# Transformer block: latent attention, convolution, gating and pooling branches, and MLP

A Trainium2 kernel in Tile, and a series of changes to it. Each change is traced through the code, then its result is given.

The kernel runs one block over 256 tokens in two row tiles of 128, with model width 2048. TensorE multiplies operands split into a high and a low part and accumulates in PSUM tiles of two tags, `bank` and `aux`, with four one-bank slots each; ScalarE and VectorE evacuate them. Generators driven by `tick()` and `until` place the work of the branches, norms and evacuations between the matmuls, and names in `done` mark what has been issued. The MLP handles its hidden width in four quarters, and `eight_sums` forms most of the down-projection from partly Winograd-style products that are gathered in `acc[0]` and `acc[1]`. The scheduler derives the waits for data from the tile accesses in code order, and `issue_after` adds an issue order only.

## The inputs

The reference program's inputs, by name, type and shape:

~~~text
x: float32 [1, 256, 2048]
positions: int32 [1, 256]
pre_mix_g: float32 [1, 2048]
w_in: float32 [1, 2048, 11840]
pool_w: float32 [1, 4, 128, 128]
pool_scale: float32 [1, 512]
pool_proj: float32 [1, 512, 2048]
conv_w: float32 [1, 31, 512]
conv_b: float32 [1, 512]
conv_norm_g: float32 [1, 512]
conv_norm_b: float32 [1, 512]
conv_proj: float32 [1, 512, 2048]
sgu_norm_g: float32 [1, 512]
sgu_norm_b: float32 [1, 512]
sgu_w: float32 [1, 4, 128, 128]
sgu_b: float32 [1, 4, 128]
sgu_proj: float32 [1, 512, 2048]
q_norm_g: float32 [1, 512]
w_uq: float32 [1, 512, 1536]
kv_norm_g: float32 [1, 512]
w_ukv: float32 [1, 512, 2048]
attn_proj: float32 [1, 1024, 2048]
w_out: float32 [1, 2048, 2048]
post_mix_g: float32 [1, 2048]
pre_mlp_g: float32 [1, 2048]
w_up: float32 [1, 2048, 8192]
w_down: float32 [1, 8192, 2048]
post_mlp_g: float32 [1, 2048]
~~~

## The kernel

This version passes the check below. Parts that the changes do not touch are left out, as marked.

~~~python
from contextlib import ExitStack
import numpy as np
import concourse.bass as bass
import concourse.tile as tile
from concourse import mybir
from concourse._compat import with_exitstack
F32 = mybir.dt.float32
F32R = mybir.dt.float32r
I32 = mybir.dt.int32
AF = mybir.ActivationFunctionType
ALU = mybir.AluOpType
AX = mybir.AxisListType
P = 128
S = 256
NT = S // P
D = 2048
KD = D // P
D_FF = 4 * D
HEADS = 8
EPS = 1e-6
CW = 31
POOL_WINDOWS = (2, 4, 8, 16)
FMAX = 3.4028234663852886e38
PC = 2048
CONSTS = P + 32 + 6 * 4 + 4 * CW
HC = 1024
NQ = 4
KQ = D_FF // NQ // P
GELU_C = 0.7978845608028654
QK_SCALE = 192 ** -0.5
TWO_PI = 6.283185307179586
SEVEN = (0, 2, 4, 6)
SEVEN_G = (1, 3, 5)
def _parts(x, n):
    out = []
    for _ in range(n - 1):
        m, e = np.frexp(x)
        c = float(np.ldexp(np.trunc(np.ldexp(m, 11)), int(e) - 11))
        out.append(c)
        x -= c
    out.append(float(np.float32(x)))
    return out
class Tasks:
    def __init__(self):
        self.now, self.live = 0, []
    def spawn(self, gen):
        self.live.append([self.now, gen])
    def tick(self):
        self.now += 1
        for t in list(self.live):
            if t[0] <= self.now:
                try:
                    t[0] = self.now + next(t[1])
                except StopIteration:
                    self.live.remove(t)
    def until(self, done):
        while not done():
            self.tick()
@with_exitstack
def trunk(ctx: ExitStack, tc: tile.TileContext, t: dict):
    nc = tc.nc
    V, A, G, T = nc.vector, nc.scalar, nc.gpsimd, nc.tensor
    cst = ctx.enter_context(tc.tile_pool(name="cst", bufs=1))
    wp = ctx.enter_context(tc.tile_pool(name="wp", bufs=1))
    big = ctx.enter_context(tc.tile_pool(name="big", bufs=1))
    sm = ctx.enter_context(tc.tile_pool(name="sm", bufs=2))
    pp = ctx.enter_context(tc.tile_pool(name="pp", bufs=4, space=bass.MemoryType.PSUM))
# ... lines 68 to 70 left out
    def w1(name):
        return sm.tile([P, S], F32, tag="w1", name=name, bufs=6)
    def w2(name):
        return sm.tile([P, 512], F32, tag="w2", name=name, bufs=5)
    def bank(name):
        return pp.tile([P, 512], F32, tag="bank", name=name)
    def aux(name):
        return pp.tile([P, 512], F32, tag="aux", name=name)
    def split(src, hi, lo):
        a = A.copy(hi, src)
        return a, V.tensor_tensor(lo, src, hi.bitcast(F32), ALU.subtract)
    def w_items():
        def plain(src, lo=0, hi=None):
            for i in range(lo, src.shape[0] if hi is None else hi):
                yield src[i], PC, HC
# ... lines 86 to 126 left out
    def seven(raw):
        b4 = raw.rearrange("p (a b n) -> p a b n", a=2, b=2)
        def first():
            V.tensor_tensor(b4[:, :, 0], b4[:, 1], b4[:, :, 0], ALU.subtract)
        def second():
            V.tensor_tensor(b4[:, 1, 1], b4[:, 1, 1], b4[:, 0, 0], ALU.subtract)
            V.tensor_tensor(b4[:, 0, 1], b4[:, 0, 1], b4[:, 1, 1], ALU.subtract)
        return [(b4[:, 0], first), (b4[:, 1, 1], second), (b4[:, :, 0], None), (b4[:, :, 1], None)]
    def w_emit():
        if not pending:
# ... lines 137 to 140 left out
            raw = wp.tile([P, PC], F32, tag="raw", name="raw", bufs=3)
# ... lines 142 to 158 left out
        hi = wp.tile([P, HC], F32R, tag="hi", name="hi", bufs=4)
        lo = wp.tile([P, HC], F32R, tag="lo", name="lo", bufs=4)
# ... lines 161 to 168 left out
        return True
    def w_get(ahead=3):
        while len(ready) <= ahead and w_emit():
            pass
        return ready.pop(0)
    def mm_tok(o, xs, k, tk, w, off, ncol, first, last):
        hi, lo = w
        xh = xs[:, k, 0, tk * P:(tk + 1) * P]
        xl = xs[:, k, 1, tk * P:(tk + 1) * P]
        wh, wl = hi[:, off:off + ncol], lo[:, off:off + ncol]
        T.matmul(o, xh, wh, start=first, stop=False)
        T.matmul(o, xh, wl, start=False, stop=False)
        T.matmul(o, xl, wh, start=False, stop=last)
    def mm_nat(banks, xs, k, w, off, ncol, first, last):
        for tk in range(NT):
            mm_tok(banks[tk][:, :ncol], xs, k, tk, w, off, ncol, first, last)
    def wide(ps, xs, k, w, off, first, last):
        T.matmul(ps, w[0][:, off:off + P], xs[:, k].rearrange("p a s -> p (a s)"), start=first, stop=last)
    def narrow(ps, xs, k, w, off):
        T.matmul(ps[:, :S], w[1][:, off:off + P], xs[:, k, 0], start=False, stop=False)
    def chunk_nat(banks, xs, nk):
        for k in range(0, nk, 2):
            w = w_get()
            for j in range(2):
                mm_nat(banks, xs, k + j, w, j * 512, 512, k + j == 0, k + j == nk - 1)
            tick()
    def block_tr(ps, xs):
        w = w_get()
        for j in range(8):
# ... lines 198 to 207 left out
    def join(out, ps):
        r = w1("jn")
        A.copy(r, ps[:, S:])
        V.tensor_tensor(out, ps[:, :S], r, ALU.add)
    def small(name, n=1):
        return cst.tile([P, n], F32, name=name)
    mhalf = cst.tile([P, NT], F32, name="mhalf")
    G.memset(mhalf, -0.5)
    def rsqrt(out, var, n, root=None):
        u = w1("nw")[:, :n]
        if root is None:
            G.tensor_tensor(out, var, mhalf[:, :n], ALU.pow)
        else:
            V.reciprocal(out, root)
        if n == 1:
            V.scalar_tensor_tensor(u, out, var, out, ALU.mult, ALU.mult)
        else:
            V.tensor_tensor(u, out, out, ALU.mult)
            V.tensor_tensor(u, u, var, ALU.mult)
        V.tensor_scalar(u, u, -0.5, 1.5, ALU.mult, ALU.add)
        V.tensor_tensor(out, out, u, ALU.mult)
    def cols_of(widths):
        o = 0
        for w in widths:
            yield slice(o, o + w)
            o += w
    g_in = small("g_in", KD)
    warm = small("warm", NT)
    hx = big.tile([P, KD, NT, S], F32R, tag="A", name="hx")
    xT = big.tile([P, KD, S], F32, tag="B", name="xT")
# ... lines 238 to 240 left out
    ones = cst.tile([P, P], F32, name="ones")
# ... lines 242 to 246 left out
    def add_square(k):
        sq = sq2 if k == 0 else w2("xsq").rearrange("p (a s) -> p a s", a=2)
        with tc.issue_after(newest[0]):
            A.activation(sq, xT[:, k:k + 2], AF.Square)
        if k:
            with tc.issue_after(newest[1]):
                V.tensor_tensor(sq2, sq2, sq, ALU.add)
    consts = cst.tile([P, CONSTS], F32, name="consts")
# ... lines 255 to 257 left out
    pos = cst.tile([P, NT], I32, name="pos")
# ... lines 259 to 276 left out
    amask = cst.tile([P, 3, P], F32, name="amask")
# ... lines 278 to 282 left out
    br = bp.enter_context(tc.tile_pool(name="br", bufs=1))
    def t4(name):
        return br.tile([P, 1024], F32, tag="t4", name=name, bufs=6)
    def x8(name):
        return br.tile([P, 4, 2, S], F32R, tag="x8", name=name, bufs=3)
    def x16(name):
        return br.tile([P, 8, 2, S], F32R, tag="x16", name=name)
    rstd = small("rstd", NT)
    rrow = cst.tile([P, S], F32, name="rrow")
    sin = cst.tile([P, NT, 32], F32, name="sin")
    cos = cst.tile([P, NT, 32], F32, name="cos")
    aw = big.tile([P, 8192], F32, tag="B", name="aw")
# ... lines 295 to 300 left out
    cqx, ckvx = lat[:, :4], lat[:, 4:]
    def part_of(zs, cn=None):
        cn = cn or t4("cn")
        for i in range(NT):
            for ps, o, w in zs[i]:
                A.activation(cn[:, i * 512 + o:i * 512 + o + w], ps[:, :w], AF.Copy, scale=rstd[:, i:i + 1])
        return cn
    def latent(zs, xs, gain, name, cn=None):
        st = small(f"st_{name}", NT)
        cn = part_of(zs, cn)
        yield 0
        for i in range(NT):
            A.activation(w2("sq"), cn[:, i * 512:(i + 1) * 512], AF.Square, accum_out=st[:, i:i + 1])
        V.tensor_scalar(st, st, 1.0 / 512, EPS, ALU.mult, ALU.add)
        r2 = small(f"r2_{name}", NT)
        rsqrt(r2, st, NT)
        for i in range(NT):
            c = cn[:, i * 512:(i + 1) * 512]
            V.tensor_scalar(c, c, r2[:, i:i + 1], None, ALU.mult)
        yield 3
        for c in range(4):
            tp = aux("tp")
            for i in range(NT):
                T.transpose(tp[:, i * P:(i + 1) * P], cn[:, i * 512 + c * P:i * 512 + (c + 1) * P], ident)
            A.activation(xs[:, c, 0], tp[:, :S], AF.Copy, scale=gain[:, c:c + 1])
            V.scalar_tensor_tensor(xs[:, c, 1], tp[:, :S], gain[:, c:c + 1], xs[:, c, 0].bitcast(F32),
                                   ALU.mult, ALU.subtract)
            yield 1
        done.add(name)
    def spread(out, v):
        for i in range(NT):
            V.tensor_scalar(out[:, i * P:(i + 1) * P], ident, 0.0, v[:, i:i + 1], ALU.mult, ALU.add)
    half = []
    def setup():
        for k in range(KD - 6, KD, 2):
            add_square(k)
        V.tensor_tensor(sq2[:, 0], sq2[:, 0], sq2[:, 1], ALU.add)
        yield 2
        ps = aux("xs")
        for i in range(NT):
            T.matmul(ps[:, i:i + 1], sq2[:, 0, i * P:(i + 1) * P], ones[:, :1], start=True, stop=True)
        yield 1
        ss = small("ss", NT)
        V.tensor_scalar(ss, ps[:, :NT], 512.0 / D, EPS, ALU.mult, ALU.add)
        rsqrt(rstd, ss, NT)
        rep = w1("rep")
        spread(rep, rstd)
        yield 0
        spawn(latent([[(zq[i], 0, 512)] for i in range(NT)], cqx, qg, "cq"))
        half.append(part_of([[(zkv[i][0], 0, 288)] for i in range(NT)]))
        yield 0
        ps = aux("rb_ps")
        for i in range(NT):
            T.matmul(ps[:, i * P:(i + 1) * P], rep[:, i * P:(i + 1) * P], ident, start=True, stop=True)
        V.tensor_copy(rrow, ps[:, :S])
        posf = small("posf", NT)
        V.tensor_copy(posf, pos)
        ang = w1("ang")[:, :64].rearrange("p (a b) -> p a b", a=NT)
        for i in range(NT):
            V.tensor_scalar(ang[:, i], invf, posf[:, i:i + 1], None, ALU.mult)
        rnd = w1("rnd")[:, :64].rearrange("p (a b) -> p a b", a=NT)
        MAGIC = 12582912.0
        for step in (TWO_PI * 4096, TWO_PI):
            V.tensor_scalar(rnd, ang, 1.0 / step, None, ALU.mult)
            V.tensor_scalar(rnd, rnd, MAGIC, MAGIC, ALU.add, ALU.subtract)
            for c in _parts(step, 4):
                V.scalar_tensor_tensor(ang, rnd, -c, ang, ALU.mult, ALU.add)
            yield 1
        PI = 3.1415925
        V.tensor_scalar(ang, ang, PI, -PI, ALU.min, ALU.max)
        V.tensor_scalar(rnd, ang, -1.0, None, ALU.mult)
        V.tensor_tensor(rnd, rnd, ang, ALU.max)
        V.tensor_scalar(rnd, rnd, -1.0, 1.5707963267948966, ALU.mult, ALU.add)
        A.activation(sin, ang, AF.Sin)
        A.activation(cos, rnd, AF.Sin)
        done.add("setup")
    spawn(setup())
    k = 0
    for step in (3, 3, 3, 3, 2, 2):
        w = w_get()
        for j in range(step):
            mm_nat([z[1] for z in zkv], hx, k, w, j * 288, 288, k == 0, k == KD - 1)
            k += 1
        tick()
    until(lambda: "setup" in done)
    def rope_key():
        krn = w1("krn").rearrange("p (a b) -> p a b", a=NT)
        krt = w1("krt")[:, :P].rearrange("p (a b) -> p a b", a=4)
        for i in range(NT):
            src = zkv[i][1][:, 224:288]
            x1, x2 = src[:, :32], src[:, 32:]
            ci, si = cos[:, i], sin[:, i]
            for j, (a, b) in enumerate(((x1, ci), (x2, si), (x2, ci), (x1, si))):
                V.scalar_tensor_tensor(krt[:, j], a, rstd[:, i:i + 1], b, ALU.mult, ALU.mult)
            for h in range(2):
                V.tensor_tensor(krn[:, i, h * 64:h * 64 + 32], krt[:, 0], krt[:, 1], ALU.subtract)
                V.tensor_tensor(krn[:, i, h * 64 + 32:h * 64 + 64], krt[:, 2], krt[:, 3], ALU.add)
        yield 3
        tp = aux("tpk")
        for i in range(NT):
            T.transpose(tp[:, i * P:(i + 1) * P], krn[:, i], ident)
        yield 1
        for a in range(2):
            r = slice(a * 64, a * 64 + 64)
            V.tensor_copy(kr[r, a], tp[r, :S])
            G.memset(kr[64 - a * 64:P - a * 64, a], 0.0)
        done.add("kr")
    spawn(rope_key())
    spawn(latent([[(zkv[i][1], 288, 224)] for i in range(NT)], ckvx, kvg, "ckv", half[0]))
    glu = t4("glu").rearrange("p (b s) -> p b s", b=4)
    cy = t4("cy").rearrange("p (b s) -> p b s", b=4)
    cx = x8("cx")
    rate = [1]
    def conv_glu(b, pa, pg):
        a, g = w1("cva"), w1("cvg")
        for o, ps in ((g, pg), (a, pa)):
            join(o, ps)
            V.tensor_tensor(o, o, rrow, ALU.mult)
        yield 1
        A.activation(g, g, AF.Sigmoid)
        V.tensor_tensor(glu[:, b], a, g, ALU.mult)
        done.add(f"glu{b}")
    def conv():
        n = 0
        for b in range(4):
            while f"glu{b}" not in done:
                yield 1
            for w in range(CW):
                c = cw[:, b, CW - 1 - w:CW - w]
                with tc.issue_after(newest[1]):
                    if w == 0:
                        V.tensor_scalar(cy[:, b], glu[:, b], c, cb[:, b:b + 1], ALU.mult, ALU.add)
                    else:
                        y = cy[:, b, w:]
                        V.scalar_tensor_tensor(y, glu[:, b, :S - w], c, y, ALU.mult, ALU.add)
# ... lines 436 to 439 left out
        yield 1
        ps = aux("cm")
        for b in range(4):
            T.matmul(ps[:, :S], ones, cy[:, b], start=b == 0, stop=b == 3)
# ... lines 444 to 476 left out
    for b in range(4):
# ... lines 478 to 480 left out
        spawn(conv_glu(b, *ps))
    def heads_tr(xs, dst):
        for i in range(2):
            ws = [w_get(), w_get(2)]
# ... lines 485 to 530 left out
    def head(h):
# ... lines 532 to 539 left out
        st = sm.tile([P, 16], F32, tag="hst", name="hst", bufs=3)
# ... lines 541 to 562 left out
    def heads():
        yield 2
        for h in range(HEADS):
            spawn(head(h))
            yield 3
    until(lambda: {"kr", "qr"} <= done)
    spawn(heads())
    def gelu2(dst, x):
        a = t4("ge")
        A.activation(a, x, AF.Square)
        yield 1
        V.tensor_scalar(a, a, 0.044715, 1.0, ALU.mult, ALU.add)
        V.tensor_tensor(a, a, x, ALU.mult)
        A.activation(a, a, AF.Tanh, scale=GELU_C)
        yield 1
        V.scalar_tensor_tensor(dst, a, 1.0, x, ALU.add, ALU.mult)
# ... lines 579 to 615 left out
    def sgu_mix():
        yield 1
        yield from gelu2(su, su)
        while "sv" not in done:
            yield 1
        yield 1
        for g in range(4):
            ps = aux("sgp")
            for n in range(NT):
                T.matmul(ps[:, n * P:(n + 1) * P], sv[:, n * 512 + g * P:n * 512 + (g + 1) * P], sguw[:, g],
                         start=True, stop=True)
            yield 1
            w = w1("sgt")
            V.tensor_tensor(w.rearrange("p (n s) -> p n s", n=NT), ps[:, :S].rearrange("p (n s) -> p n s", n=NT),
                            sgub[:, g].unsqueeze(1).broadcast_to([P, NT, P]), ALU.add)
            V.scalar_tensor_tensor(w, w, 0.5, su[:, g * S:(g + 1) * S], ALU.mult, ALU.mult)
            split(w, sgx[:, g, 0], sgx[:, g, 1])
        done.add("sgu")
    for b in range(4):
        ps = bank("su")
        block_tr(ps, hx)
        c = su[:, b * S:(b + 1) * S]
        join(c, ps)
        V.tensor_tensor(c, c, rrow, ALU.mult)
    spawn(sgu_mix())
    px = x8("px")
    def pool(zp):
        pa = t4("pa")
        for i in range(NT):
            A.activation(pa[:, i * 512:(i + 1) * 512], zp[i], AF.Copy, scale=rstd[:, i:i + 1])
        poolw = w2("poolw").rearrange("p (g s) -> p g s", g=4)
        G.dma_start(poolw, t["pool_w"])
        for h in range(2):
# ... lines 649 to 651 left out
            for g in range(2 * h, 2 * h + 2):
                ps = aux("pg")
                T.matmul(ps[:, :S], pa[:, g * P:(g + 1) * P], band[:, g % 2, 0], start=True, stop=False)
                T.matmul(ps[:, P:S], pa[:, 512 + g * P:512 + (g + 1) * P], band[:, g % 2, 1, P:],
                         start=False, stop=True)
                yield 1
                w = w1("pgt")
                V.tensor_copy(w, ps[:, :S])
                yield 2
                ps = aux("pw")
                T.matmul(ps[:, :S], poolw[:, g], w, start=True, stop=True)
                yield 1
                A.activation(px[:, g, 0], ps[:, :S], AF.Copy, scale=pscale[:, g:g + 1])
                V.scalar_tensor_tensor(px[:, g, 1], ps[:, :S], pscale[:, g:g + 1], px[:, g, 0].bitcast(F32),
                                       ALU.mult, ALU.subtract)
        done.add("pool")
    zp = [bank(f"zp{i}") for i in range(NT)]
    chunk_nat(zp, hx, KD)
    spawn(pool(zp))
    rate[0] = 3
    M1, M7, M5, M6, M2, M4, M3, M8 = range(8)
    S1, S3, S2, S4 = range(4)
    def sums(ue, uo):
        s = w2("s")
        s1, s3, s_2, s4 = (s[:, o * P:(o + 1) * P] for o in range(4))
        V.tensor_tensor(s1, ue[:, P:], uo[:, P:], ALU.add)
        V.tensor_tensor(s3, ue[:, :P], ue[:, P:], ALU.subtract)
        V.tensor_tensor(s_2, s1, ue[:, :P], ALU.subtract)
        V.tensor_tensor(s4, uo[:, :P], s_2, ALU.subtract)
        return s
    def eight_sums(xs, sx, which, evac):
        def row(k, i):
            return tuple(xs[:, k, a, i * P:(i + 1) * P] for a in range(2))
        def products():
            for p in range(8):
                a11, a21, a12, a22 = row(2 * p, 0), row(2 * p, 1), row(2 * p + 1, 0), row(2 * p + 1, 1)
                if p in which:
                    u1, u3, u2, u4 = (sx(which.index(p), o) for o in range(4))
                    yield (M1, a11, 0), (M2, a12, 512)
                    yield (M3, u4, 0),
                    yield (M7, u3, 512), (M5, u1, 0)
                    yield (M4, a22, 0), (M6, u2, 512)
                else:
                    yield (M2, a11, 0), (M2, a12, 512), (M4, a21, 0), (M4, a22, 512)
                    yield (M3, a11, 0), (M3, a12, 512), (M8, a21, 0), (M8, a22, 512)
        pieces = list(products())
        left = [sum(m[0] == b for piece in pieces for m in piece) for b in range(8)]
        ps = [None] * 8
        for piece in pieces:
            hi, lo = w_get()
            due, late[:] = list(late), []
            for b, (xh, xl), off in piece:
                first = ps[b] is None
                if first:
                    ps[b] = (bank if b < 4 else aux)("sum")
                left[b] -= 1
                wh, wl = hi[:, off:off + 512], lo[:, off:off + 512]
                T.matmul(ps[b], xh, wh, start=first, stop=False)
                T.matmul(ps[b], xh, wl, start=False, stop=False)
                T.matmul(ps[b], xl, wh, start=False, stop=not left[b])
                if not left[b]:
                    late.append(lambda b=b: evac(b, ps))
            for e in due:
                e()
            tick()
    late = []
    def settle():
        for e in late:
            e()
        late.clear()
    mx = []
    def merge(j, acc):
        yield 2
        for c in range(0, 4, 2):
            tp = aux("tpm")
            for e in range(2):
                for i in range(NT):
                    T.transpose(tp[:, e * S + i * P:e * S + (i + 1) * P],
                                acc[:, i, (c + e) * P:(c + e + 1) * P], ident)
            k = j * 4 + c
            tv = tp.rearrange("p (e s) -> p e s", e=2)
            split(tv, mx[0][:, k:k + 2, 0], mx[0][:, k:k + 2, 1])
            yield 1
        done.add(f"mx{j}")
    sh9 = cst.tile([P, 2, P], F32R, name="sh9")
    def sh(i, o):
        if o == S4:
            return tuple(hx[:, 2 * SEVEN_G[i], a, P:] for a in range(2))
        n = i * 3 + o
        if n == 8:
            return sh9[:, 0], sh9[:, 1]
        return tuple(mx[0][:, 12 + n // 2, n % 2, a * P:(a + 1) * P] for a in range(2))
    def hx_sums():
        mx.append(big.tile([P, KD, 2, S], F32R, tag="B", name="mx"))
        for i, p in enumerate(SEVEN_G):
            u = w2("hxu").rearrange("p (e s) -> p e s", e=2)
            V.tensor_tensor(u, hx[:, 2 * p:2 * p + 2, 0].bitcast(F32), hx[:, 2 * p:2 * p + 2, 1].bitcast(F32), ALU.add)
            s = sums(u[:, 0], u[:, 1])
            yield 1
            for o in range(4):
                split(s[:, o * P:(o + 1) * P], *sh(i, o))
            yield 1
        done.add("sh")
    order = ((ox, {f"head{h}" for h in range(HEADS)}, 8), (sgx, {"sgu"}, 4), (px, {"pool"}, 4), (cx, {"conv"}, 4))
    def t4n(name):
        return t4(name).rearrange("p (a n) -> p a n", a=NT)
    for j in range(4):
        acc = None
        gts = [None] * 4
        for n, (xs, need, nk) in enumerate(order):
            if j == 0:
                zg = [bank(f"zg{i}") for i in range(NT)]
                chunk_nat(zg, hx, KD)
                gts[n] = t4n("gt")
# ... lines 766 to 811 left out
    spawn(merge(3, last))
    def tok_group(ps, xs, k0, tk, ws, first, last):
        n = 2 * len(ws)
        for j in range(n):
            mm_tok(ps, xs, k0 + j, tk, ws[j // 2], (j % 2) * 512, 512, first and j == 0, last and j == n - 1)
    def row_gain(name):
        g = mp.tile([P, D], F32, tag="rg", name="rg", bufs=2)
        G.dma_start(g, t[name].partition_broadcast(P))
        return g
    def total(parts, n, name):
        pre = small(name + "p")
        V.tensor_reduce(pre, parts[:, :n - 1], AX.X, ALU.add)
        V.tensor_scalar(pre, pre, 1.0 / D, EPS, ALU.mult, ALU.add)
        def rest(beside=None):
            o = small(name)
            root = small(name + "s")
            A.activation(root, parts[:, n - 1:n], AF.Sqrt, scale=1.0 / D, bias=pre)
            var = small(name + "v")
            v = V.scalar_tensor_tensor(var, parts[:, n - 1:n], 1.0 / D, pre, ALU.mult, ALU.add)
            if beside:
                with tc.issue_after(v.ins):
                    beside()
            rsqrt(o, var, 1, root)
            return o
        return rest
    def cols(c):
        return slice(c * 512, (c + 1) * 512)
    st = [small(f"ost{i}", 4) for i in range(NT)]
    A.activation(warm, ident[:, :NT], AF.Sqrt)
    r1 = [None] * NT
    for c in range(4):
        ps = [bank(f"o{i}") for i in range(NT)]
        for k in range(0, KD if c < 3 else 8, 2):
            if c == 0 and k == 12:
# ... lines 846 to 848 left out
                mp = ctx.enter_context(tc.tile_pool(name="mp", bufs=1))
                oo = mp.tile([P, NT, D], F32, tag="oo", name="oo")
                og = mp.tile([P, NT, D], F32, tag="og", name="og")
                xg = mp.tile([P, NT, D], F32, tag="xg", name="xg")
# ... lines 853 to 859 left out
        def square_o(i):
            A.activation(w2("sq"), ps[i], AF.Square, accum_out=st[i][:, c:c + 1])
        def gain_o(i):
            V.tensor_tensor(oo[:, i, cols(c)], ps[i], pmg[:, cols(c)], ALU.mult)
# ... lines 864 to 874 left out
    h2 = big.tile([P, KD, 2, S], F32R, tag="A", name="h2")
    rest = [total(st[i], 4, f"r1{i}") for i in range(NT)]
    hn = {}
    def first_norm(i):
        square_o(i)
        V.tensor_tensor(og[:, i, cols(3)], ps[i], pg, ALU.mult)
        r1[i] = rest[i]()
    def hn_part(i, c):
        hn[i, c] = w2("hn")
        V.scalar_tensor_tensor(hn[i, c], og[:, i, cols(c)], r1[i], xg[:, i, cols(c)], ALU.mult, ALU.add)
    def h2_part(i, c):
        tp = aux("tph")
        for e in range(4):
            T.transpose(tp[:, e * P:(e + 1) * P], hn[i, c][:, e * P:(e + 1) * P], ident)
        s = slice(i * P, (i + 1) * P)
        split(tp.rearrange("p (e s) -> p e s", e=4), h2[:, c * 4:c * 4 + 4, 0, s], h2[:, c * 4:c * 4 + 4, 1, s])
# ... lines 891 to 906 left out
    hn_part(1, 1)
    wu.append(w_get(0))
    tok_group(zu[0], h2, 4, 0, wu[2:3], False, False)
    h2_part(1, 0)
    tok_group(zu[0], h2, 6, 0, wu[3:], False, False)
    h2_part(1, 1)
    hn_part(0, 2)
    hn_part(0, 3)
    tok_group(zu[1], h2, 0, 1, wu[:2], True, False)
    h2_part(0, 2)
    wv = [w_get(0)]
    tok_group(zu[1], h2, 4, 1, wu[2:], False, False)
    h2_part(0, 3)
    hn_part(1, 2)
    wv.append(w_get(0))
    hn_part(1, 3)
    tok_group(zu[0], h2, 8, 0, wv, False, False)
    h2_part(1, 2)
    tok_group(zu[1], h2, 8, 1, wv, False, False)
    wv = [w_get(0), w_get(0)]
    h2_part(1, 3)
    tok_group(zu[0], h2, 12, 0, wv, False, True)
    tok_group(zu[1], h2, 12, 1, wv, False, True)
    for i in range(NT):
        gain_o(i)
    st2 = [small(f"st2{i}", 4) for i in range(NT)]
    r2sq = [small(f"r2sq{i}") for i in range(NT)]
    def second_norm():
        G.dma_start(xr, t["x"].rearrange("(a p) d -> p a d", p=P))
        yield 6
        for i in range(NT):
            for c in range(4):
                V.scalar_tensor_tensor(xr[:, i, cols(c)], oo[:, i, cols(c)], r1[i], xr[:, i, cols(c)],
                                       ALU.mult, ALU.add)
                A.activation(w2("sq"), xr[:, i, cols(c)], AF.Square, accum_out=st2[i][:, c:c + 1])
                yield 1
            r = total(st2[i], 4, f"r2{i}")()
            V.tensor_tensor(r2sq[i], r, r, ALU.mult)
        G.dma_start(kept, xr)
        done.add("r2")
    def keep_sums(p, ue, uo):
        i = SEVEN.index(p)
        split(sums(ue, uo), sx[:, i, 0], sx[:, i, 1])
    def first_hidden(fx):
        u = []
        for i in range(NT):
            a = w2("u0")
            A.activation(a, zu[i], AF.Relu)
            A.activation(a, a, AF.Square)
            u.append(a)
        yield 2
        for c in range(0, 4, 2):
            tp = aux("tpu")
            for e in range(2):
                for i in range(NT):
                    T.transpose(tp[:, e * S + i * P:e * S + (i + 1) * P], u[i][:, (c + e) * P:(c + e + 1) * P], ident)
            split(tp.rearrange("p (e s) -> p e s", e=2), fx[:, c:c + 2, 0], fx[:, c:c + 2, 1])
            if c // 2 in SEVEN:
                uc = w2("uc")
                A.copy(uc, tp)
                keep_sums(c // 2, uc[:, :S], uc[:, S:])
            yield 1
        done.add("u0")
    stage = [mp.tile([P, PC], F32, tag="rg", name="stage", bufs=2) for _ in range(2)]
    dr = ctx.enter_context(tc.tile_pool(name="dr", bufs=1, space=bass.MemoryType.DRAM))
    kept = dr.tile([P, NT, D], F32, name="kept")
    xr = mp.tile([P, NT, D], F32, tag="og", name="xr")
    sx = mp.tile([P, len(SEVEN), 2, 512], F32R, tag="xg", name="sx")
    fst = [small(f"fst{i}", 4 + i) for i in range(NT)]
    acc = [None, None]
    def sx_at(i, o):
        return tuple(sx[:, i, a, o * P:(o + 1) * P] for a in range(2))
    def combine(h):
        def add(a, b):
            with tc.issue_after(newest[1]):
                V.tensor_tensor(acc[h][:, a], acc[h][:, a], acc[h][:, b], ALU.add)
        yield 10
        add(M2, M1)
        add(M1, M6)
        yield 1
        add(M7, M1)
        add(M4, M7)
        yield 1
        add(M1, M5)
        add(M3, M1)
        yield 1
        add(M7, M5)
        add(M8, M7)
        done.add(("sum", h))
    def row_at(i, c):
        return acc[c // 2][:, (M2, M3, M4, M8)[i * 2 + c % 2]]
    def square_f(i, c):
        A.activation(w2("sq"), row_at(i, c), AF.Square, scale=r2sq[i], accum_out=fst[i][:, c:c + 1])
    for q in range(NQ):
        fx = big.tile([P, KQ, 2, S], F32R, tag="B", name="fx")
        if q == 0:
            spawn(first_hidden(fx))
            spawn(second_norm())
        if q == NQ - 1:
            spawn(combine(1))
        ue = None
        for b in range(4 if q == 0 else 0, KQ):
            ps = bank("up")
            block_tr(ps, h2)
            u = w1("u")
            join(u, ps)
            V.scalar_tensor_tensor(u, u, 0.0, u, ALU.max, ALU.mult)
            split(u, fx[:, b, 0], fx[:, b, 1])
            if b // 2 in SEVEN:
                if b % 2:
                    keep_sums(b // 2, ue, u)
                ue = u
            if q == NQ - 1 and b == 3:
                spawn(combine(0))
        until(lambda: q < NQ - 1 or {("sum", 0), ("sum", 1)} <= done)
        until(lambda: {"u0", "r2"} <= done)
        if q == 0:
            acc[0] = mp.tile([P, 8, 512], F32, tag="oo", name="acc0")
            acc[1] = mp.tile([P, 8, 512], F32, tag="og", name="acc1")
        if q == NQ - 1:
            break
        def evac(h, b, ps):
            if q == 0:
                A.copy(acc[h][:, b], ps[b])
            else:
                e = stage[b // 4][:, b % 4 * 512:(b % 4 + 1) * 512]
                A.copy(e, ps[b])
                G.dma_start(acc[h][:, b], e, accum_op=ALU.add)
        for h in range(2):
            eight_sums(fx, sx_at, SEVEN, lambda b, ps, h=h: evac(h, b, ps))
        settle()
    pog = row_gain("post_mlp_g")
    xr = mp.tile([P, NT, D], F32, tag="xg", name="xr")
    def gain_f(i, c):
        V.scalar_tensor_tensor(row_at(i, c), row_at(i, c), r2sq[i], pog[:, cols(c)], ALU.mult, ALU.mult)
    part = {}
    def evac_l(b, ps):
        if b in (M1, M5):
            part[b] = w2("m")
            A.copy(part[b], ps[b])
        if b == M6:
            part[M6], part[M7] = w2("u2"), w2("u3")
            V.tensor_tensor(part[M6], ps[M6], part[M1], ALU.add)
            V.tensor_tensor(part[M7], ps[M7], part[M6], ALU.add)
            V.tensor_tensor(part[M6], part[M6], part[M5], ALU.add)
            V.tensor_tensor(part[M5], part[M5], part[M7], ALU.add)
            for m, p in ((M2, M1), (M4, M7), (M3, M6), (M8, M5)):
                V.tensor_tensor(acc[0][:, m], acc[0][:, m], part[p], ALU.add)
        if b in (M2, M4, M3, M8):
            V.tensor_tensor(acc[0][:, b], ps[b], acc[0][:, b], ALU.add)
            square_f(int(b in (M4, M8)), int(b in (M3, M8)))
    eight_sums(fx, sx_at, SEVEN, evac_l)
    G.dma_start(xr, kept)
    ps = [bank(f"dn{i}") for i in range(NT)]
    for k in range(0, KQ, 2):
        w = w_get()
        for j in range(2):
            mm_nat(ps, fx, k + j, w, j * 512, 512, k + j == 0, k + j == KQ - 1)
        if k == 0:
            settle()
        if 2 <= k < 10:
            i, c = divmod(k // 2 - 1, 2)
            gain_f(i, c)
        tick()
    def evac_f(i, c):
        V.tensor_tensor(row_at(i, c), ps[i], row_at(i, c), ALU.add)
        square_f(i, c)
    for i in range(NT):
        evac_f(i, 2)
        gain_f(i, 2)
    ps = [bank(f"dn{i}") for i in range(NT)]
    for k in range(0, 8, 2):
        w = w_get()
        for j in range(2):
            mm_nat(ps, fx, k + j, w, j * 512, 512, k + j == 0, False)
    rest0 = total(fst[0], 4, "rf0")
    ws = [w_get(0) for _ in range(4)]
    def put(i, r, c):
        f = row_at(i, c)
        V.scalar_tensor_tensor(f, f, r, xr[:, i, cols(c)], ALU.mult, ALU.add)
        nc.sync.dma_start(t["out"][i * P:(i + 1) * P, cols(c)], f)
    tok_group(ps[0], fx, 8, 0, ws, False, True)
    evac_f(0, 3)
    ra = rest0(lambda: gain_f(0, 3))
    for c in range(3):
        put(0, ra, c)
    tok_group(ps[1], fx, 8, 1, ws[:2], False, True)
    f = row_at(1, 3)
    V.tensor_tensor(f, ps[1], f, ALU.add)
    ends = [aux(f"end{h}")[:, :S] for h in range(2)]
    for h in range(2):
        for j in range(4):
            mm_tok(ends[h], fx, 12 + j, 1, ws[2 + j // 2], j % 2 * 512 + h * S, S, j == 0, j == 3)
    def sum_h(h):
        g = f[:, h * S:(h + 1) * S]
        e = V.tensor_tensor(g, ends[h], g, ALU.add)
        A.activation(w1("sq"), g, AF.Square, scale=r2sq[1], accum_out=fst[1][:, 3 + h:4 + h])
        return e
    def gain_h(h):
        g = f[:, h * S:(h + 1) * S]
        V.scalar_tensor_tensor(g, g, r2sq[1], pog[:, 3 * 512 + h * S:3 * 512 + (h + 1) * S], ALU.mult, ALU.mult)
    e = sum_h(0)
    with tc.issue_after(e.ins):
        put(0, ra, 3)
    gain_h(0)
    rest1 = total(fst[1], 5, "rf1")
    sum_h(1)
    rb = rest1(lambda: gain_h(1))
    for c in range(4):
        put(1, rb, c)
def _natural(w, n=512, kp=4):
    K, N = w.shape
    a = w.reshape(K // P // kp, kp, P, N // n, n).transpose(3, 0, 2, 1, 4)
    return a.reshape(-1, P, kp * n)
def _blocks(w):
    K, N = w.shape
    return w.reshape(K // P, P, N // P, P).transpose(2, 1, 0, 3).reshape(N // P, P, K)
def _cols(v, n=4):
    return v.reshape(n, P).T
def _band():
    s = np.arange(S)
    band = np.zeros((P, 4, NT, S), np.float32)
    for g, w in enumerate(POOL_WINDOWS):
        lag = s[None, :] - s[:, None]
        m = ((lag >= 0) & (lag < w)) / np.minimum(s + 1, w)[None, :] - np.eye(S)
        band[:, g] = m.reshape(NT, P, S).transpose(1, 0, 2)
    return band
def kernel(**inputs):
# ... lines 1135 to 1147 left out
    def cat(a):
        return _natural(a.reshape(512, -1))
    arrays = {
# ... lines 1151 to 1155 left out
        "w_su": _blocks(w_su), "w_sv": _natural(w_sv), "w_q": _natural(w_q), "w_kv": kvp,
        "w_g": _natural(w_in[:, offs[-1]:]).reshape(16, 4, P, PC),
        "w_uqn": cat(uq[:, :, :128]), "w_uqr": cat(uq[:, :, 128:]),
        "w_ukn": cat(ukv[:, :, :128]), "w_uv": cat(ukv[:, :, 128:]),
# ... lines 1160 to 1167 left out
        "w_up0": _natural(i["w_up"][0][:, :512]), "w_up": _blocks(i["w_up"][0][:, 512:]),
        "w_down": _natural(i["w_down"][0]).reshape(4, NQ, KQ // 4, P, PC).transpose(1, 0, 2, 3, 4).reshape(-1, P, PC),
        "band": _band(),
        "consts": np.concatenate([
# ... lines 1172 to 1178 left out
    t = {k: nc.dram_tensor(f"in_{k}", v.shape, mybir.dt.from_np(v.dtype), kind="ExternalInput").ap()
         for k, v in arrays.items()}
    t["out"] = nc.dram_tensor("out_x", (S, D), F32, kind="ExternalOutput").ap()
# ... lines 1182 to 1186 left out
~~~

## The check

Each version is built for the chip and then run in the instruction-level simulator with its race detector on. The run must end, and the outputs must be finite and agree with the reference within bounds. A version can fail by a data race (a PSUM bank conflict among them), a semaphore race, a deadlock, NaN or inf, wrong values, a read of memory that it has not written, or a refusal by the build. The simulator fills memory that was never written with NaN and refuses most reads of bytes that still belong to an earlier tile. Tile gives a tile its slot at its first write; tiles of one tag take their slots in the order in which the code first writes them, while other ready work may be reordered; a deadlock over slots is found when the kernel is built.

## Change 1, to the kernel above

~~~diff
--- before.py
+++ after.py
@@ -1085,29 +1085,26 @@
         f = row_at(i, c)
         V.scalar_tensor_tensor(f, f, r, xr[:, i, cols(c)], ALU.mult, ALU.add)
         nc.sync.dma_start(t["out"][i * P:(i + 1) * P, cols(c)], f)
-    tok_group(ps[0], fx, 8, 0, ws, False, True)
-    evac_f(0, 3)
-    ra = rest0(lambda: gain_f(0, 3))
-    for c in range(3):
-        put(0, ra, c)
     tok_group(ps[1], fx, 8, 1, ws[:2], False, True)
     f = row_at(1, 3)
     V.tensor_tensor(f, ps[1], f, ALU.add)
     ends = [aux(f"end{h}")[:, :S] for h in range(2)]
+    tok_group(ps[0], fx, 8, 0, ws, False, True)
+    evac_f(0, 3)
+    ra = rest0(lambda: gain_f(0, 3))
     for h in range(2):
         for j in range(4):
             mm_tok(ends[h], fx, 12 + j, 1, ws[2 + j // 2], j % 2 * 512 + h * S, S, j == 0, j == 3)
+    for c in range(4):
+        put(0, ra, c)
     def sum_h(h):
         g = f[:, h * S:(h + 1) * S]
-        e = V.tensor_tensor(g, ends[h], g, ALU.add)
+        V.tensor_tensor(g, ends[h], g, ALU.add)
         A.activation(w1("sq"), g, AF.Square, scale=r2sq[1], accum_out=fst[1][:, 3 + h:4 + h])
-        return e
     def gain_h(h):
         g = f[:, h * S:(h + 1) * S]
         V.scalar_tensor_tensor(g, g, r2sq[1], pog[:, 3 * 512 + h * S:3 * 512 + (h + 1) * S], ALU.mult, ALU.mult)
-    e = sum_h(0)
-    with tc.issue_after(e.ins):
-        put(0, ra, 3)
+    sum_h(0)
     gain_h(0)
     rest1 = total(fst[1], 5, "rf1")
     sum_h(1)
~~~

The change issues the last down-projection matmuls of row tile 1 into ps[1] before those of row tile 0 into ps[0], and moves all four put(0, ra, c) calls behind the ends matmuls, without issue_after. Two things are to be checked: whether ps[0], ps[1] and ends each receive their full accumulation before VectorE reads them, and whether put(0, ra, 3) reads row_at(0, 3) only after gain_f(0, 3).

`ps[0]` and `ps[1]` are 512-column float32 tiles, one 2 KiB bank each. The loop `for k in range(0, 8, 2)` gives both k = 0 to 7, starting at k = 0. `tok_group(ps[1], fx, 8, 1, ws[:2], False, True)` adds k = 8 to 11, and `tok_group(ps[0], fx, 8, 0, ws, False, True)` adds k = 8 to 15. Each tile of `ends` takes k = 12 to 15 from `ws[2]` and `ws[3]` in its own `aux` bank; the Trainium skill's PSUM page says that a start clears bits in its own bank only. Both row tiles therefore get 16 steps. `V.tensor_tensor(f, ps[1], f, ALU.add)`, `evac_f(0, 3)` and `sum_h` each stand after the last matmul into what they read, and the scheduler makes them wait on it.

`row_at(0, 3)` is `acc[1][:, M3]`. `evac_f(0, 3)` writes it, `gain_f(0, 3)` scales it inside `rest0`, and the four puts stand after `rest0` has returned `ra`. That read-after-write is tracked without `issue_after`. Of `acc`, `sum_h` and `gain_h` touch only `acc[1][:, M8]`, so `put(0, ra, 3)` reads the scaled row.

Verdict: it passes the check.

Result: the version passed the check.

## Change 2, on top of change 1

~~~diff
--- before.py
+++ after.py
@@ -679,7 +679,9 @@
         V.tensor_tensor(s_2, s1, ue[:, :P], ALU.subtract)
         V.tensor_tensor(s4, uo[:, :P], s_2, ALU.subtract)
         return s
-    def eight_sums(xs, sx, which, evac):
+    def sum_bank(b):
+        return (bank if b in (M1, M7, M5, M6) else aux)("sum")
+    def eight_sums(xs, sx, which, evac, ps=None):
         def row(k, i):
             return tuple(xs[:, k, a, i * P:(i + 1) * P] for a in range(2))
         def products():
@@ -696,7 +698,11 @@
                     yield (M3, a11, 0), (M3, a12, 512), (M8, a21, 0), (M8, a22, 512)
         pieces = list(products())
         left = [sum(m[0] == b for piece in pieces for m in piece) for b in range(8)]
-        ps = [None] * 8
+        ps = ps or {}
+        fresh = set(range(8)) - set(ps)
+        for b in (M1, M7, M5, M6, M2, M4, M3, M8):
+            if b in fresh:
+                ps[b] = sum_bank(b)
         for piece in pieces:
             hi, lo = w_get()
             due, late[:] = list(late), []
~~~

The change adds sum_bank and an optional ps argument to eight_sums, and creates the eight PSUM tiles before the loop over pieces instead of at first use inside it. Two things are to be checked: whether the tiles of tags bank and aux still obtain slots in the order of their first writes, and whether the first matmul into each ps[b] is issued with start=True.

The line `M1, M7, M5, M6, M2, M4, M3, M8 = range(8)` makes `b in (M1, M7, M5, M6)` the same test as `b < 4`: four `bank` tiles and four `aux` tiles, for four slots of each tag. A `tile()` call claims no slot. The first matmul into each tile does, inside the loop and in code order, so creating the tiles early leaves the slot order intact.

The loop still computes `first = ps[b] is None` and passes `start=first`. Every `ps[b]` is now a tile on entry, so `first` is False throughout and no matmul of the call starts a group. With `SEVEN_G`, whose operands `hx_sums` prepares, p = 0 is outside `which`, and the first product is `(M2, a11, 0)`, in an `aux` tile. `pool` passes its `aux("pw")` tiles through the same four slots and fills columns 0 to 255. A matmul without start reads its destination to add to it where the written bit is set, so the first one into `sum` reads bytes that still belong to the slot's earlier tile, such as a `pw`. By the Trainium skill's PSUM page a chip would add wherever the written bit is set, and so take in that tile's data.

Verdict: it reads memory that it has not written, or goes out of bounds.

Result: the version read memory that it had not written, or went out of bounds.

~~~text
RuntimeError: Attempt to read data for psum tensor sum_3301 (id: 118) accessed memory that's potentially conflicting with
  - pw_2782 (line 78, id: 100)
~~~

## Change 3, to the kernel above

~~~diff
--- before.py
+++ after.py
@@ -349,10 +349,6 @@
         spawn(latent([[(zq[i], 0, 512)] for i in range(NT)], cqx, qg, "cq"))
         half.append(part_of([[(zkv[i][0], 0, 288)] for i in range(NT)]))
         yield 0
-        ps = aux("rb_ps")
-        for i in range(NT):
-            T.matmul(ps[:, i * P:(i + 1) * P], rep[:, i * P:(i + 1) * P], ident, start=True, stop=True)
-        V.tensor_copy(rrow, ps[:, :S])
         posf = small("posf", NT)
         V.tensor_copy(posf, pos)
         ang = w1("ang")[:, :64].rearrange("p (a b) -> p a b", a=NT)
@@ -373,6 +369,13 @@
         V.tensor_scalar(rnd, rnd, -1.0, 1.5707963267948966, ALU.mult, ALU.add)
         A.activation(sin, ang, AF.Sin)
         A.activation(cos, rnd, AF.Sin)
+        rep = w1("rep")
+        spread(rep, rstd)
+        yield 2
+        ps = aux("rb_ps")
+        for i in range(NT):
+            T.matmul(ps[:, i * P:(i + 1) * P], rep[:, i * P:(i + 1) * P], ident, start=True, stop=True)
+        V.tensor_copy(rrow, ps[:, :S])
         done.add("setup")
     spawn(setup())
     k = 0
~~~

The change moves the rb_ps matmuls and the copy into rrow to the end of setup, where a second rep is allocated and filled by spread, while the first rep stays. Two things are to be checked: whether rrow is written before its first reader in code order, and whether the w1 slots suffice with both rep tiles, ang and rnd.

`done.add("setup")` stands after `V.tensor_copy(rrow, ps[:, :S])`, and the main code holds at `until(lambda: "setup" in done)`. The readers of `rrow`, in `conv_glu` and in the `su` loop, are spawned or written after that line. `latent`, which `setup` spawns, scales by `rstd`, `r2` and `gain` and does not read `rrow`. `rstd` is only read between the two spreads, so the second `rep` gets the same values. The two matmuls into `rb_ps` both start in one bank; the Trainium skill's PSUM page says that a start clears bits and not data, so the first half survives. `rrow` is complete before its first reader.

The tag `w1` has `bufs=6`. This stretch uses `nw` of the first `rsqrt`, the first `rep`, `ang`, `rnd`, `nw` of the `cq` latent and the second `rep`: six tiles. The first `rep` is accessed only by the two writes of `spread`. Both `nw` tiles end inside `rsqrt`, and `ang` and `rnd` end at the two `AF.Sin` activations, written before the second spread. None of these holders needs a later `w1` tile to be released, so the slots suffice and no circle of waits can close.

Verdict: it passes the check.

Result: the version passed the check.

## Change 4, to the kernel above

~~~diff
--- before.py
+++ after.py
@@ -343,16 +343,10 @@
         ss = small("ss", NT)
         V.tensor_scalar(ss, ps[:, :NT], 512.0 / D, EPS, ALU.mult, ALU.add)
         rsqrt(rstd, ss, NT)
-        rep = w1("rep")
-        spread(rep, rstd)
         yield 0
         spawn(latent([[(zq[i], 0, 512)] for i in range(NT)], cqx, qg, "cq"))
         half.append(part_of([[(zkv[i][0], 0, 288)] for i in range(NT)]))
         yield 0
-        ps = aux("rb_ps")
-        for i in range(NT):
-            T.matmul(ps[:, i * P:(i + 1) * P], rep[:, i * P:(i + 1) * P], ident, start=True, stop=True)
-        V.tensor_copy(rrow, ps[:, :S])
         posf = small("posf", NT)
         V.tensor_copy(posf, pos)
         ang = w1("ang")[:, :64].rearrange("p (a b) -> p a b", a=NT)
@@ -373,6 +367,13 @@
         V.tensor_scalar(rnd, rnd, -1.0, 1.5707963267948966, ALU.mult, ALU.add)
         A.activation(sin, ang, AF.Sin)
         A.activation(cos, rnd, AF.Sin)
+        rep = w1("rep")
+        spread(rep, rstd)
+        yield 2
+        ps = aux("rb_ps")
+        for i in range(NT):
+            T.matmul(ps[:, i * P:(i + 1) * P], rep[:, i * P:(i + 1) * P], ident, start=True, stop=True)
+        V.tensor_copy(rrow, ps[:, :S])
         done.add("setup")
     spawn(setup())
     k = 0
@@ -967,43 +968,50 @@
                 keep_sums(c // 2, uc[:, :S], uc[:, S:])
             yield 1
         done.add("u0")
-    stage = [mp.tile([P, PC], F32, tag="rg", name="stage", bufs=2) for _ in range(2)]
+    stage = mp.tile([P, PC], F32, tag="rg", name="stage", bufs=2)
     dr = ctx.enter_context(tc.tile_pool(name="dr", bufs=1, space=bass.MemoryType.DRAM))
     kept = dr.tile([P, NT, D], F32, name="kept")
     xr = mp.tile([P, NT, D], F32, tag="og", name="xr")
     sx = mp.tile([P, len(SEVEN), 2, 512], F32R, tag="xg", name="sx")
     fst = [small(f"fst{i}", 4 + i) for i in range(NT)]
     acc = [None, None]
-    def sx_at(i, o):
-        return tuple(sx[:, i, a, o * P:(o + 1) * P] for a in range(2))
-    def combine(h):
+    def combine(h, final):
         def add(a, b):
-            with tc.issue_after(newest[1]):
-                V.tensor_tensor(acc[h][:, a], acc[h][:, a], acc[h][:, b], ALU.add)
-        yield 10
+            V.tensor_tensor(acc[h][:, a], acc[h][:, a], acc[h][:, b], ALU.add)
+        yield 6 if h else 4
         add(M2, M1)
+        final(0, 2 * h, M2)
         add(M1, M6)
         yield 1
         add(M7, M1)
         add(M4, M7)
+        final(1, 2 * h, M4)
         yield 1
         add(M1, M5)
         add(M3, M1)
+        final(0, 2 * h + 1, M3)
         yield 1
         add(M7, M5)
         add(M8, M7)
+        final(1, 2 * h + 1, M8)
         done.add(("sum", h))
     def row_at(i, c):
         return acc[c // 2][:, (M2, M3, M4, M8)[i * 2 + c % 2]]
-    def square_f(i, c):
+    def square_f(i, c, *_):
         A.activation(w2("sq"), row_at(i, c), AF.Square, scale=r2sq[i], accum_out=fst[i][:, c:c + 1])
+    def half_f(ps, h):
+        s = slice(h * S, (h + 1) * S)
+        f = row_at(1, 3)[:, s]
+        e = V.tensor_tensor(f, ps[:, :S], f, ALU.add)
+        A.activation(w1("sq"), f, AF.Square, scale=r2sq[1], accum_out=fst[1][:, 3 + h:4 + h])
+        return e, f
     for q in range(NQ):
         fx = big.tile([P, KQ, 2, S], F32R, tag="B", name="fx")
         if q == 0:
             spawn(first_hidden(fx))
             spawn(second_norm())
         if q == NQ - 1:
-            spawn(combine(1))
+            spawn(combine(1, lambda *a: None))
         ue = None
         for b in range(4 if q == 0 else 0, KQ):
             ps = bank("up")
@@ -1016,61 +1024,36 @@
                 if b % 2:
                     keep_sums(b // 2, ue, u)
                 ue = u
-            if q == NQ - 1 and b == 3:
-                spawn(combine(0))
-        until(lambda: q < NQ - 1 or {("sum", 0), ("sum", 1)} <= done)
         until(lambda: {"u0", "r2"} <= done)
         if q == 0:
             acc[0] = mp.tile([P, 8, 512], F32, tag="oo", name="acc0")
             acc[1] = mp.tile([P, 8, 512], F32, tag="og", name="acc1")
-        if q == NQ - 1:
-            break
         def evac(h, b, ps):
             if q == 0:
                 A.copy(acc[h][:, b], ps[b])
             else:
-                e = stage[b // 4][:, b % 4 * 512:(b % 4 + 1) * 512]
+                e = stage[:, b * 512:(b + 1) * 512] if b < 4 else w2("e")
                 A.copy(e, ps[b])
                 G.dma_start(acc[h][:, b], e, accum_op=ALU.add)
-        for h in range(2):
-            eight_sums(fx, sx_at, SEVEN, lambda b, ps, h=h: evac(h, b, ps))
+        for h in range(2 if q < NQ - 1 else 1):
+            eight_sums(fx, lambda i, o: tuple(sx[:, i, a, o * P:(o + 1) * P] for a in range(2)), SEVEN,
+                       lambda b, ps, h=h: evac(h, b, ps))
         settle()
+    def gain_f(i, c):
+        f = row_at(i, c)
+        V.scalar_tensor_tensor(f, f, r2sq[i], pog[:, cols(c)], ALU.mult, ALU.mult)
     pog = row_gain("post_mlp_g")
     xr = mp.tile([P, NT, D], F32, tag="xg", name="xr")
-    def gain_f(i, c):
-        V.scalar_tensor_tensor(row_at(i, c), row_at(i, c), r2sq[i], pog[:, cols(c)], ALU.mult, ALU.mult)
-    part = {}
-    def evac_l(b, ps):
-        if b in (M1, M5):
-            part[b] = w2("m")
-            A.copy(part[b], ps[b])
-        if b == M6:
-            part[M6], part[M7] = w2("u2"), w2("u3")
-            V.tensor_tensor(part[M6], ps[M6], part[M1], ALU.add)
-            V.tensor_tensor(part[M7], ps[M7], part[M6], ALU.add)
-            V.tensor_tensor(part[M6], part[M6], part[M5], ALU.add)
-            V.tensor_tensor(part[M5], part[M5], part[M7], ALU.add)
-            for m, p in ((M2, M1), (M4, M7), (M3, M6), (M8, M5)):
-                V.tensor_tensor(acc[0][:, m], acc[0][:, m], part[p], ALU.add)
-        if b in (M2, M4, M3, M8):
-            V.tensor_tensor(acc[0][:, b], ps[b], acc[0][:, b], ALU.add)
-            square_f(int(b in (M4, M8)), int(b in (M3, M8)))
-    eight_sums(fx, sx_at, SEVEN, evac_l)
     G.dma_start(xr, kept)
+    until(lambda: ("sum", 1) in done)
+    spawn(combine(0, square_f))
+    def evac_f(i, c):
+        f = row_at(i, c)
+        e = V.tensor_tensor(f, ps[i], f, ALU.add)
+        square_f(i, c)
+        return e
     ps = [bank(f"dn{i}") for i in range(NT)]
-    for k in range(0, KQ, 2):
-        w = w_get()
-        for j in range(2):
-            mm_nat(ps, fx, k + j, w, j * 512, 512, k + j == 0, k + j == KQ - 1)
-        if k == 0:
-            settle()
-        if 2 <= k < 10:
-            i, c = divmod(k // 2 - 1, 2)
-            gain_f(i, c)
-        tick()
-    def evac_f(i, c):
-        V.tensor_tensor(row_at(i, c), ps[i], row_at(i, c), ALU.add)
-        square_f(i, c)
+    chunk_nat(ps, fx, KQ)
     for i in range(NT):
         evac_f(i, 2)
         gain_f(i, 2)
~~~

The change builds rrow at the end of setup, uses one stage tile plus w2("e"), accumulates the last quarter's first half through evac, and runs combine(0, square_f) beside chunk_nat. Two things are to be checked: whether every row_at(i, c) is scaled by r2sq and pog exactly once before put reads it, and whether combine(0, square_f) fills its fst columns before total reads them.

`put` computes `f * r + xr` and sends it out, so each row must first be multiplied by `r2sq` and `pog`. The calls that do this are `gain_f(i, 2)` for both i, `gain_f(0, 3)` through `rest0`, and `gain_h(0)` and `gain_h(1)` for the two halves of `row_at(1, 3)`. The loop that called `gain_f(i, c)` for c = 0 and 1 at k = 2 to 8 is deleted, and `chunk_nat(ps, fx, KQ)` in its place scales nothing. `square_f` applies `r2sq` only on the way into its scratch tile and its `fst` column. Four rows, c = 0 and 1 of both row tiles, are scaled zero times.

`combine(0, square_f)` waits with `yield 4`, so it ends on tick 1 + 4 + 3 = 8. `KQ` is 16 and `chunk_nat` ticks once per two steps: 8 ticks. The last `square_f(1, 1)` is thus issued before `total(fst[0], 4, "rf0")`, and the `fst` columns are filled in time.

The norms `ra` and `rb` assume scaled rows, but `put(0, ra, c)` and `put(1, rb, c)` multiply raw ones for c = 0 and 1, so columns 0 to 1023 of the output are wrong.

Verdict: it gives wrong values.

Result: the version gave wrong values.

~~~text
output 0 (1, 256, 2048): relative error 4.854e-01 (under 2e-2 is asked for); farthest at (0, 159, 798): -430.0464782714844 for -202.0753936767578
~~~

## Change 5, on top of change 1

~~~diff
--- before.py
+++ after.py
@@ -349,10 +349,6 @@
         spawn(latent([[(zq[i], 0, 512)] for i in range(NT)], cqx, qg, "cq"))
         half.append(part_of([[(zkv[i][0], 0, 288)] for i in range(NT)]))
         yield 0
-        ps = aux("rb_ps")
-        for i in range(NT):
-            T.matmul(ps[:, i * P:(i + 1) * P], rep[:, i * P:(i + 1) * P], ident, start=True, stop=True)
-        V.tensor_copy(rrow, ps[:, :S])
         posf = small("posf", NT)
         V.tensor_copy(posf, pos)
         ang = w1("ang")[:, :64].rearrange("p (a b) -> p a b", a=NT)
@@ -373,6 +369,13 @@
         V.tensor_scalar(rnd, rnd, -1.0, 1.5707963267948966, ALU.mult, ALU.add)
         A.activation(sin, ang, AF.Sin)
         A.activation(cos, rnd, AF.Sin)
+        rep = w1("rep")
+        spread(rep, rstd)
+        yield 2
+        ps = aux("rb_ps")
+        for i in range(NT):
+            T.matmul(ps[:, i * P:(i + 1) * P], rep[:, i * P:(i + 1) * P], ident, start=True, stop=True)
+        V.tensor_copy(rrow, ps[:, :S])
         done.add("setup")
     spawn(setup())
     k = 0
~~~

The change defers the matmuls into rb_ps and the write of rrow until after sin and cos in setup, filling another rep there and keeping the earlier rep and its spread. Two things are to be checked: whether the earlier rep, which then has no reader, gives back its w1 slot, and whether every read of rrow follows its write at the end of setup.

The earlier `rep` is written by `spread(rep, rstd)`, which issues NT = 2 `V.tensor_scalar` writes, and nothing else accesses it. A tile's release depends on its accessors, here those two writes, so a missing reader delays nothing. Binding the name `rep` again makes a second tile, which takes a slot at its own first write. Even if none were released, `nw`, `rep`, the latent's `nw`, `ang`, `rnd` and the second `rep` would be six tiles for the six slots of `w1`. The slot comes back, and the second `rep` has one.

The write `V.tensor_copy(rrow, ps[:, :S])` follows the `rb_ps` matmuls and precedes `done.add("setup")`. `rb_ps` takes one of four `aux` slots beside the `tp` tiles of `latent`, and each `tp` is read by its ScalarE and VectorE instructions before the next `yield`, so none of them holds its slot for `rb_ps`. The main code passes `until(lambda: "setup" in done)` only afterwards. `conv_glu` and the `su` loop, which multiply by `rrow`, come later in code order, and the scheduler makes those VectorE reads depend on the copy.

Verdict: it passes the check.

Result: the version passed the check.
